# A change to a kernel

A Trainium2 kernel in raw Bass. Each change is traced through the code before it is run; then its result is given, and at the end why.

## The inputs

From the reference program:

~~~python
D_MODEL = 1024
BATCH = 1
SEQ = 256
DEPTH = 2
GRID_W = 64
CTX_LEN = 256
EPS = 1e-6
F_FLOOR = 1e-20
N_MOD = 6
HG_WIDTH = 512
HG_HEADS = 4
HG_DIM = HG_WIDTH // HG_HEADS
CHUNK = 16
SC_WIDTH = 512
SC_HALF = SC_WIDTH // 2
CONV_W = 3
IN_COLS = 5 * HG_WIDTH + 3 * SC_WIDTH
SPLITS = tuple(HG_WIDTH * i for i in range(1, 6)) + (5 * HG_WIDTH + SC_WIDTH, 5 * HG_WIDTH + 2 * SC_WIDTH)
PEER_HEADS = 8
PEER_QDIM = 256
PEER_HALF = PEER_QDIM // 2
N_KEYS = 128
N_EXPERTS = N_KEYS * N_KEYS
PEER_TOPK = 16
PEER_BLOCK = 128
DEPTH_2 = 4
N_MIXERS = 3
N_META = 16
NORM_EPS = 1e-6
FOX_HEADS = 16
FOX_HEAD_DIM = D_MODEL // FOX_HEADS
FOX_Q_BLOCK = 128
FOX_IN = 4 * D_MODEL + FOX_HEADS
GLA_HEADS = 4
GLA_DK = D_MODEL // 2 // GLA_HEADS
GLA_DV = D_MODEL // GLA_HEADS
GLA_GATE_RANK = 16
GLA_GATE_NORMALIZER = 16.0
GLA_CHUNK = 64
GLA_QK = GLA_HEADS * GLA_DK
GLA_V = GLA_HEADS * GLA_DV
GLA_IN = 2 * GLA_QK + 2 * GLA_V + GLA_GATE_RANK
GDN_HEADS = 8
GDN_DK = 128
GDN_DV = 128
def setup_inputs(seed=0):
    out = dict(first_inputs(seed))
    for name, value in second_inputs(seed + 1).items():
        if name != "x":
            out[name + "_2"] = value
    return out
def setup_inputs(seed=0):
    import zlib
    import numpy as np
    out = dict(_drawn_inputs(seed))
    spreads = {}
    factors = {'ctx': 2.673,
     'c_ctx': 3.692,
     'fox_q_gain_2': 8.0,
     'fox_k_gain_2': 8.0,
     'gla_o_gain_2': 4.93,
     'gdn_o_gain_2': 7.38}
    for name, (base, spread) in spreads.items():
        noise = np.random.default_rng([zlib.crc32(name.encode()), seed]).standard_normal(out[name].shape)
        drawn = base * np.exp(spread * noise) if base else spread * noise
        out[name] = __import__('jax').numpy.asarray(drawn.astype(out[name].dtype))
    for name, factor in factors.items():
        out[name] = (out[name] * factor).astype(out[name].dtype)
    return out
~~~

## The kernel

This version passes the check below. Parts that the changes do not touch are left out, as marked.

~~~python
import numpy as np
from collections import namedtuple
from contextlib import ExitStack, contextmanager
import concourse.bass as bass
from concourse import mybir
from concourse.alu_op_type import AluOpType as ALU
F32 = mybir.dt.float32
F32R = mybir.dt.float32r
I32 = mybir.dt.int32
U32 = mybir.dt.uint32
ACT = mybir.ActivationFunctionType
AX = mybir.AxisListType.X
P = 128
D = 1024
KD = D // P
EPS = 1e-6
SEQ = 256
TWO = 2 * SEQ
DEPTH = 2
HG_HEADS = 4
GRID_W = 64
PEER_HEADS = 8
TOPK = 16
N_KEYS = 128
SEL = PEER_HEADS * TOPK
LEVELS = 7
META = 16
T2 = META + SEQ
TILES2 = ((0, 128), (128, 128), (256, 16))
FOX_HEADS = 16
DK_FOX = 64
GDN_HEADS = 8
D_FF = 2816
KF = D_FF // P
# ... lines 35 to 37 left out
NEG = -1e30
SMALL = {}
def small_columns():
    at = 0
    for name, n in (("c_ctx", KD), ("c", KD), ("b_mod", DEPTH * 48), ("norm1_g", DEPTH * KD),
                    ("norm2_g", DEPTH * KD), ("conv_w", DEPTH * 12), ("lb_logits", DEPTH * 8),
                    ("final_g", KD), ("norm_mix_2", 4 * KD), ("norm_ffn_2", 4 * KD),
                    ("fox_q_gain_2", 2), ("fox_k_gain_2", 2), ("gla_b_alpha_2", 4),
                    ("gla_o_gain_2", 2), ("gdn_conv_w_2", 96), ("gdn_o_gain_2", 1)):
        SMALL[name] = (at, n)
        at += n
    return at
N_SMALL = small_columns()
# ... lines 51 to 58 stand in the diff
N_CONST = const_columns()
def constants():
    c = np.zeros((P, N_CONST), np.float32)
    def put(name, value):
        a, n = CONST[name]
        c[:, a:a + n] = value
    i = np.arange(P)
# ... lines 66 to 72 stand in the diff
    fwd = np.zeros((P, LEVELS, P), np.float32)
    for l in range(LEVELS):
        m = 1 << l
        same = (i[:, None] // (2 * m)) == (i[None, :] // (2 * m))
        left = (i // m) % 2 == 0
        fwd[:, l] = same & left[:, None] & ~left[None, :]
        both[:, l] = same & (left[:, None] != left[None, :])
# ... lines 80 to 86 stand in the diff
    def __init__(self, nc):
        self.nc, self.stages, self.used, self.done = nc, 0, 0, 0
@contextmanager
def stage(k, name, signals):
    k.stages += 1
    sems = [k.nc.alloc_semaphore(f"{name}_{s}_{k.stages}") for s in signals.split()]
    with k.nc.Block(no_gpsimd_drain=True) as block:
        yield block, namedtuple("Signals", signals)(*sems)
    if sems:
        k.nc.clear_and_free_semaphores(sems)
    k.nc.all_engine_barrier()
def sbuf(k, es, name, shape, dtype=F32):
    k.stages += 1
    return es.enter_context(k.nc.sbuf_tensor(f"{name}_{k.stages}", shape, dtype))
# ... lines 101 to 109 left out
def plan_weights(a):
    units = []
    def chunks(w, order):
        for c in order:
            units.append((w[c], w.shape[-1]))
    for l in range(DEPTH):
        chunks(a.w_mod[l], range(48))
    for l in range(DEPTH):
        chunks(a.w_in[l], range(32))
        chunks(a.w_out[l], range(8))
        chunks(a.peer_wq[l], range(16))
    for i in range(4):
        kind, j = i % 3, i // 3
        w_in, extra, w_out = {0: (a.fox_w_in_2, a.fox_w_f, a.fox_w_out_2), 1: (a.gla_w_in_2, a.gla_w_a, a.gla_w_out_2),
                              2: (a.gdn_w_in_2, a.gdn_w_ab, a.gdn_w_out_2)}[kind]
        chunks(w_in[j], range(w_in.shape[1]))
        chunks(extra[j], range(extra.shape[1]))
# ... lines 127 to 135 left out
def load_unit(k, sp, u):
    if u < len(k.units):
        src, n = k.units[u]
        sp.dma_start(k.ring[:, u % RING, 0:n], src).then_inc(k.landed[u % RING], 16)
class Norm:
# ... lines 141 to 146 left out
        self.total = sbuf(k, es, "total", [P, T])
        self.rstd = self.total
        self.bank = k.bank[BANKS - 1][:, 0:T]
# ... lines 150 to 154 left out
    def act_root(self, act, s):
        act.wait_ge(s.sum, 1)
        act.activation(self.rstd[:, :], self.bank, ACT.Ln, scale=1.0 / D, bias=self.k.eps[:, 0:1]).then_inc(s.logged, 1)
        act.wait_ge(s.logged, 1)
        act.activation(self.rstd[:, :], self.rstd[:, :], ACT.Exp, scale=-0.5).then_inc(s.root, 1)
# ... lines 160 to 166 left out
    def pe_sum(self, pe, s):
        pe.wait_ge(s.added, KD - 1)
        pe.matmul(self.bank, self.k.ones, self.total[:, :], start=True, stop=True).then_inc(s.sum, 1)
    def dve_add(self, dve, s):
        for c in range(1, KD):
# ... lines 172 to 174 left out
            dve.tensor_tensor(self.total[:, :], self.sq[:, 0, :] if c == 1 else self.total[:, :], self.sq[:, c, :],
                              ALU.add).then_inc(s.added, 1)
# ... lines 177 to 191 left out
        def _(act):
            norm.act_squares(act, s)
            norm.act_root(act, s)
        @block.tensor
        def _(pe):
            norm.pe_sum(pe, s)
        @block.vector
        def _(dve):
            norm.dve_add(dve, s)
            for c in range(KD):
                norm.dve_scale(dve, s, c)
def project(k, name, outs, x, evict, by=None, extra="", finish=None, split_x=None, norm=None, tables=False):
# ... lines 204 to 206 left out
    before = k.done
    k.done += n_units
    KT, T = x.shape[1], x.shape[2]
# ... lines 210 to 213 left out
    with ExitStack() as es, stage(k, name, signals) as (block, s):
        if split_x is None:
            high, low = (sbuf(k, es, n, [P, KT, T], F32R) for n in ("x_high", "x_low"))
        else:
            high, low = split_x
# ... lines 219 to 226 left out
        def _(sp):
            for u in range(n_units):
                sp.wait_ge(s.w_low, u + 1)
                load_unit(k, sp, first + u + RING)
        @block.tensor
        def _(pe):
            if norm is not None:
                norm.pe_sum(pe, s)
            for u, (c, j) in enumerate(unit_of):
                n, m, t0, nt = outs[c]
                if j == 0 and c >= BANKS:
                    old = c - BANKS
                    pe.wait_ge(took[by(old)], sum(by(i) == by(old) for i in range(old + 1)))
                pe.wait_ge(s.w_low, u + 1)
                slot = u % SPLIT
                for i in range(min(KD, KT - j * KD)):
# ... lines 243 to 245 left out
                    cols = slice(i * m, i * m + P)
# ... lines 247 to 264 left out
        def _(act):
# ... lines 266 to 268 left out
            def begin(first_units):
# ... lines 270 to 274 left out
                if split_x is None:
                    for t in range(KT):
# ... lines 277 to 279 left out
                        act.copy(high[:, t, :], x[:, t, :]).then_inc(s.x_high, 1)
# ... lines 281 to 305 left out
def copy(k, eng, out, in_):
    if eng is k.nc.scalar:
        return eng.copy(out, in_)
    return eng.tensor_copy(out, in_)
# ... lines 310 to 313 left out
        def _(pe):
            for g, group in enumerate(groups):
                if g >= BANKS:
                    pe.wait_ge((s.act_took, s.dve_took)[g % 2], (g - BANKS) // 2 + 1)
                for i, (out, in_) in enumerate(group):
                    m, n = in_.shape
                    last = pe.transpose(k.bank[g % BANKS][0:n, i * P:i * P + m], in_, k.ident[0:m, 0:m])
                last.then_inc(s.turned, 1)
# ... lines 322 to 330 left out
        def _(act):
            take(act, 0, s.act_took)
        @block.vector
        def _(dve):
            take(dve, 1, s.dve_took)
def modulation(k):
    with ExitStack() as es:
        cond = sbuf(k, es, "cond", [P, KD, 2])
        parts = sbuf(k, es, "parts", [P, KD, 2, 2], F32R)
        with stage(k, "cond", "done high") as (block, s):
            @block.scalar
            def _(act):
                act.activation(cond[:, :, 0], k.small("c_ctx"), ACT.Silu)
                act.activation(cond[:, :, 1], k.small("c"), ACT.Silu).then_inc(s.done, 1)
                act.wait_ge(s.done, 1)
                act.copy(parts[:, :, 0, :], cond[:, :, :]).then_inc(s.high, 1)
            @block.vector
            def _(dve):
                dve.wait_ge(s.high, 1)
                dve.tensor_tensor(parts[:, :, 1, :], cond[:, :, :], parts[:, :, 0, :].bitcast(F32), ALU.subtract)
# ... lines 351 to 353 left out
        with stage(k, "modulate", "w_high w_low took turned added multiplied") as (block, s):
            rows = sbuf(k, es, "rows", [4, 2, 4 * P])
            w_high, w_low = (sbuf(k, es, n, [P, 2, 4, D], F32R) for n in ("w_high", "w_low"))
            fold = k.const("fold")[0:4, :]
            @block.sync
            def _(sp):
                for u in range(n_units):
                    sp.wait_ge(s.w_low, u + 1)
                    load_unit(k, sp, u + RING)
# ... lines 363 to 398 left out
            def _(dve):
                def take(g):
                    dve.wait_ge(s.turned, g + 1)
                    l, c = divmod(4 * g, 48)
                    bias = k.small("b_mod")[:, 4 * g:4 * g + 4].unsqueeze(2).broadcast_to([P, 4, 2])
# ... lines 404 to 418 left out
        total = sbuf(k, es, "total", [P, 8])
# ... lines 420 to 440 left out
        def _(act):
            load_tables(act)
            act.wait_ge(s.subs, 2)
            act.activation(e[:, :, :], e[:, :, :], ACT.Exp).then_inc(s.exps, 1)
# ... lines 445 to 450 left out
        low = sbuf(k, es, "low", [P, 2, HG_HEADS, SEQ])
        high = sbuf(k, es, "high", [P, 2, HG_HEADS, SEQ])
        @block.scalar
        def _(act):
            for d in range(2):
                act.activation(high[:, d, :, :], z[:, d * HG_HEADS:(d + 1) * HG_HEADS, :], ACT.Sigmoid).then_inc(s.sig, 1)
            for d in range(2):
                act.activation(key[:, d, :, :], z[:, d * HG_HEADS:(d + 1) * HG_HEADS, :], ACT.Sigmoid, scale=-1.0).then_inc(s.keyed, 1)
            load_tables(act)
            for d in range(2):
                act.wait_ge(s.fed, d + 1)
                act.activation(low[:, d, :, :], low[:, d, :, :], ACT.Ln).then_inc(s.logs, 1)
                act.activation(high[:, d, :, :], high[:, d, :, :], ACT.Ln).then_inc(s.logs, 1)
        @block.gpsimd
        def _(pool):
            for d in range(2):
                pool.wait_ge(s.keyed, d + 1)
                up = k.upper[:, l, d * HG_HEADS:(d + 1) * HG_HEADS].unsqueeze(2).broadcast_to([P, HG_HEADS, SEQ])
                pool.tensor_tensor(key[:, d, :, :], key[:, d, :, :], up, ALU.mult)
# ... lines 470 to 495 left out
        steps = LEVELS + 2
        shape = lambda m: [P, HG_HEADS, SEQ // (2 * m), m]
# ... lines 498 to 508 left out
        def _(pool):
            for j in range(2, steps):
                if j >= 4:
                    pool.wait_ge(s.scaled, j - 2)
                differences(pool, j).then_inc(s.apart, 1)
        @block.scalar
        def _(act):
            act.activation(gate, gate, ACT.Silu)
            load_tables(act)
            for j in range(1, steps):
                if j == 1:
                    act.wait_ge(s.first_apart, 1)
                else:
                    act.wait_ge(s.apart, j - 1)
                act.activation(dif[:, j % 3, :, :, :], dif[:, j % 3, :, :, :], ACT.Exp).then_inc(s.decayed, 1)
# ... lines 524 to 580 left out
        def _(pool):
            conv.run(pool, s)
# ... lines 583 to 634 left out
        turned = sbuf(k, es, "turned", [P, 2, 2, HG_HEADS, P])
        @block.scalar
        def _(act):
            for h in range(HG_HEADS):
                act.activation(dec[:, 0, h, :], bc[:, 0, h, :], ACT.Exp, scale=-1.0, bias=bc[:, 0, h, SEQ - 1:SEQ])
            act.activation(dec[:, 1, :, :], bc[:, 1, :, :], ACT.Exp, scale=-1.0).then_inc(s.grown, 1)
# ... lines 641 to 675 left out
        order = Order(pool, s.conv)
# ... lines 677 to 694 left out
    t0, t1 = seqs[0] * SEQ, (seqs[-1] + 1) * SEQ
# ... lines 696 to 730 left out
SLOTS = 8
# ... lines 732 to 742 left out
def peer_experts(k, a, l, tiles, qr, hT):
# ... lines 744 to 749 left out
    with ExitStack() as es, stage(k, "experts", slots + " keys scored took step chosen spread grown weights dotted "
# ... lines 751 to 754 left out
        rows = sbuf(k, es, "rows", [P, SLOTS - 2, 2 * D])
# ... lines 756 to 759 left out
        where = sbuf(k, es, "where", [P, 2, TOPK], U32)
# ... lines 761 to 763 left out
        lowest = sbuf(k, es, "lowest", [P, 4])
        total = sbuf(k, es, "total", [P, 4])
# ... lines 766 to 780 left out
        def _(sp):
            sp.dma_start(keys[:, :, :], a.peer_subkeys[l]).then_inc(s.keys, 16)
        @block.gpsimd
        def _(pool):
            for n in range(N):
                i, e = divmod(n, SEL)
                if e % TOPK == 0:
                    pool.wait_ge(s.chosen, n // TOPK + 1)
                if n >= SLOTS:
                    pool.wait_ge(s.summed, n - SLOTS + 1)
                pool.indirect_dma_start(slot(n), None, table, bass.IndirectOffsetOnAxis(ap=expert[:, i % 2, e:e + 1], axis=0)
                                        ).then_inc(landed[n % SLOTS], 16)
# ... lines 793 to 828 left out
        def _(act):
# ... lines 830 to 834 left out
            def exps(g):
                act.wait_ge(s.spread, g + 1)
                act.activation(top[:, g % 4, :], top[:, g % 4, :], ACT.Exp, bias=lowest[:, g % 4:g % 4 + 1],
                               accum_out=total[:, g % 4:g % 4 + 1]).then_inc(s.grown, 1)
# ... lines 839 to 848 left out
            for pair in range(N // 2):
# ... lines 850 to 862 left out
                act.activation(gelu[:, pair % 4, :], products[:, i % 2, e:e + 2], ACT.Gelu).then_inc(s.gelu, 1)
                if e % TOPK == 0:
                    act.wait_ge(s.weights, g + 1)
                act.wait_ge(s.gelu, pair + 1)
# ... lines 867 to 869 left out
                for j in range(2):
# ... lines 871 to 873 left out
                    act.mul(diag[:, (n + j) % 4, :], k.ident, weighed[:, pair % 4, j:j + 1]).then_inc(s.diag, 1)
# ... lines 875 to 877 left out
        def _(dve):
            full = [P, TOPK, TOPK]
            steps = 0
            def choose(g):
                nonlocal steps
                i, h = divmod(g, PEER_HEADS)
                pair = lambda ap: [ap[:, c, :] for c in range(2)]
                dve.wait_ge(s.took, 4 * i + h // 2 + 1)
                values = [scores[:, c, :] for c in (2 * h, 2 * h + 1)]
                for kind in range(2):
                    if kind == 0:
                        sets = list(zip(values, pair(best), pair(where)))
                    else:
# ... lines 891 to 893 left out
                        dve.tensor_tensor(cand[:, :, :], best[:, 0, :].unsqueeze(2).broadcast_to(full),
                                          best[:, 1, :].unsqueeze(1).broadcast_to(full), ALU.add).then_inc(s.step, 1)
# ... lines 896 to 919 left out
                dve.tensor_scalar(lowest[:, g % 4:g % 4 + 1], top[:, g % 4, 0:1], -1.0, None, ALU.mult).then_inc(s.spread, 1)
                dve.tensor_scalar(part[:, 0, :], pos[:, :], 4, None, ALU.logical_shift_right)
                dve.tensor_scalar(part[:, 1, :], pos[:, :], TOPK - 1, None, ALU.bitwise_and).then_inc(s.step, 1)
# ... lines 923 to 929 left out
                iota = k.const("iota").unsqueeze(1).broadcast_to(full)
# ... lines 931 to 949 left out
                dve.scalar_tensor_tensor(out=expert[:, i % 2, h * TOPK:(h + 1) * TOPK], in0=index[:, 0, :], scalar=float(N_KEYS),
                                         in1=index[:, 1, :], op0=ALU.mult, op1=ALU.add).then_inc(s.chosen, 1)
            def weigh(g):
# ... lines 953 to 955 left out
                dve.reciprocal(total[:, g % 4:g % 4 + 1], total[:, g % 4:g % 4 + 1]).then_inc(s.step, 1)
# ... lines 957 to 960 left out
            def add_out(i):
                t = tiles[i]
                dve.wait_ge(s.turned, i + 1)
                cols = slice(t * P, (t + 1) * P)
# ... lines 965 to 1009 left out
def turn_values(k, name, values, v):
    transpose_chunks(k, name, [(v[0:n, i, c * P:(c + 1) * P], values[:, c, t0:t0 + n])
                               for i, (t0, n) in enumerate(TILES2) for c in range(KD)])
def head_norms(k, name, sets, ones, width, mean=True, gated=None):
    chunks = [(x, c) for x, _ in sets for c in range(KD)]
    with ExitStack() as es, stage(k, name, "squares summed logged root normed") as (block, s):
        sq = sbuf(k, es, "sq", [P, len(chunks), T2])
        rstd = sbuf(k, es, "rstd", [P, len(chunks), T2])
        @block.scalar
        def _(act):
            load_tables(act)
            for n, (x, c) in enumerate(chunks):
                act.activation(sq[:, n, :], x[:, c, :], ACT.Square).then_inc(s.squares, 1)
            for n in range(len(chunks)):
                act.wait_ge(s.summed, n + 1)
                act.activation(rstd[:, n, :], k.bank[n % BANKS][:, 0:T2], ACT.Ln, scale=1.0 / width if mean else 1.0,
                               bias=k.eps[:, 0:1]).then_inc(s.logged, 1)
            for n in range(0, len(chunks), 2):
                act.wait_ge(s.logged, n + 2)
                act.activation(rstd[:, n:n + 2, :], rstd[:, n:n + 2, :], ACT.Exp, scale=-0.5).then_inc(s.root, 1)
        @block.tensor
        def _(pe):
            for n in range(len(chunks)):
                pe.wait_ge(s.squares, n + 1)
                if n >= BANKS:
                    pe.wait_ge(s.logged, n - BANKS + 1)
                pe.matmul(k.bank[n % BANKS][:, 0:T2], ones, sq[:, n, :], start=True, stop=True).then_inc(s.summed, 1)
        @block.vector
        def _(dve):
            for n in range(0, len(chunks), 2):
                dve.wait_ge(s.root, n // 2 + 1)
                x, c = chunks[n]
                dve.scalar_tensor_tensor(out=x[:, c:c + 2, :], in0=x[:, c:c + 2, :], scalar=sets[n // KD][1], in1=rstd[:, n:n + 2, :],
                                         op0=ALU.mult, op1=ALU.mult).then_inc(s.normed, 1)
            if gated is not None:
                out, gate = gated
                dve.wait_ge(s.normed, len(chunks) // 2)
                dve.tensor_tensor(out, sets[0][0], gate, ALU.mult)
def fox(k, a, j, norm):
    H = k.H
    with ExitStack() as es:
        q = sbuf(k, es, "q", [P, KD, T2])
# ... lines 1052 to 1058 stand in the diff
                if c == 32:
                    return copy(k, eng, f[:, 0, :], bank[0:FOX_HEADS, 0:T2])
                return copy(k, eng, (q, kk, values, gate)[c // 8][:, c % 8, :], bank[:, 0:T2])
            project(k, "fox_in", [(1, P, 0, T2)] * 32 + [(1, FOX_HEADS, 0, T2)], H[:, :, 0:T2], evict, norm=norm)
            turn_values(k, "fox_values", values, v)
        gq, gk = k.small("fox_q_gain_2")[:, j:j + 1], k.small("fox_k_gain_2")[:, j:j + 1]
        with ExitStack() as es2, stage(k, "fox_gates", "order absd expd lned") as (block, s):
            tmp = sbuf(k, es2, "tmp", [FOX_HEADS, T2])
# ... lines 1067 to 1079 stand in the diff
                act.wait_ge(s.absd, 1)
                act.activation(tmp[:, :], tmp[:, :], ACT.Exp, scale=-1.0).then_inc(s.expd, 1)
                act.wait_ge(s.expd, 1)
                act.activation(tmp[:, :], tmp[:, :], ACT.Ln, bias=k.one[0:FOX_HEADS, 0:1]).then_inc(s.lned, 1)
                act.activation(gate[:, :, :], gate[:, :, :], ACT.Sigmoid)
        head_norms(k, "qk_norms", [(q[:, :, :], k.qgain[:, 0:1]), (kk[:, :, :], gk)], k.ones64, DK_FOX)
        fox_attention(k, q, kk, v, gate, f)
# ... lines 1087 to 1217 stand in the diff
    NH = 4
    with ExitStack() as es:
        q = sbuf(k, es, "q", [P, NH, T2])
        kk = sbuf(k, es, "k", [P, NH, T2])
        v = sbuf(k, es, "v", [P, 3, D])
        r = sbuf(k, es, "r", [P, KD, T2])
        low = sbuf(k, es, "low", [16, T2])
# ... lines 1225 to 1228 left out
        with ExitStack() as inner:
            values = sbuf(k, inner, "values", [P, KD, T2])
            def evict(eng, c, bank, s):
                if c == 24:
                    return copy(k, eng, low[:, :], bank[0:16, 0:T2])
                if c >= NH:
                    out = kk[:, c - NH, :] if c < 8 else values[:, c - 8, :] if c < 16 else r[:, c - 16, :]
                    return copy(k, eng, out, bank[:, 0:T2])
                if eng is k.nc.scalar:
# ... lines 1238 to 1241 left out
        with ExitStack() as es2, stage(k, "gla_gates", "made order ready expd lned") as (block, s):
# ... lines 1243 to 1245 left out
            def _(pool):
                pool.memset(att[:, :, :, :], 0.0)
            @block.tensor
            def _(pe):
                for h in range(NH):
                    last = pe.matmul(k.bank[h][:, 0:T2], alpha[:, h * P:(h + 1) * P], low[:, :], start=True, stop=True)
                last.then_inc(s.made, 1)
            @block.vector
            def _(dve):
                order = Order(dve, s.order)
                bias = k.small("gla_b_alpha_2")
# ... lines 1257 to 1270 left out
            def _(act):
                load_tables(act)
                act.wait_ge(s.ready, 1)
                act.activation(tmp[:, :, :], tmp[:, :, :], ACT.Exp, scale=-1.0).then_inc(s.expd, 1)
                act.wait_ge(s.expd, 1)
                act.activation(tmp[:, :, :], tmp[:, :, :], ACT.Ln, bias=k.one[:, 0:1]).then_inc(s.lned, 1)
        gla_attention(k, q, kk, b, att, r)
        with ExitStack() as es2, stage(k, "gla_mix", "mixed dve_took squares summed logged root") as (block, s):
# ... lines 1279 to 1281 left out
            def _(pe):
                for c in range(KD):
# ... lines 1284 to 1287 left out
                    last.then_inc(s.mixed, 1)
# ... lines 1289 to 1295 left out
            def _(act):
                for c in range(KD):
                    act.wait_ge(s.mixed, c + 1)
# ... lines 1299 to 1304 left out
                act.activation(rstd[:, :, :], rstd[:, :, :], ACT.Exp, scale=-0.5).then_inc(s.root, 1)
# ... lines 1306 to 1317 left out
def gla_attention(k, q, kk, b, att, gate):
    NH = 4
    whole, full_tiles = T2, 2 * P
    steps = [("diag", 0)] + [("level", l) for l in range(LEVELS)] + [("cross", 0), ("cross", 1)]
    with ExitStack() as es, stage(k, "gla_attend", "apart decayed scaled scored took order") as (block, s):
# ... lines 1323 to 1334 left out
        def blocks(j):
            kind, l = steps[j]
# ... lines 1337 to 1343 left out
        def _(pool):
            for j in range(1, len(steps)):
                view, middle, near, far = spans(*steps[j])
                if j >= 3:
                    pool.wait_ge(s.scaled, j - 1)
                out = dif[:, j % 2, :, :]
                pool.tensor_tensor(view(out, 0), middle(b[:, :, :]).broadcast_to(near), view(b[:, :, :], 0), ALU.subtract)
                pool.tensor_tensor(view(out, 1), view(b[:, :, :], 1), middle(b[:, :, :]).broadcast_to(far), ALU.subtract).then_inc(s.apart, 1)
# ... lines 1352 to 1363 left out
        def _(dve):
            order = Order(dve, s.order)
            def factors(j):
                if j >= 2:
                    dve.wait_ge(s.scored, j - 1)
# ... lines 1369 to 1378 left out
            def take(j):
                kind, l = steps[j]
                dve.wait_ge(s.scored, j + 1)
                for n, (i, t0, t1, m) in enumerate(blocks(j)):
                    data = banks(j)[n][0:m, :].rearrange("p (h t) -> p h t", h=NH)[:, :, 0:t1 - t0]
                    out = att[0:m, i, :, t0:t1]
                    if kind == "level":
                        mask = k.fwd[0:m, l, 0:t1 - t0].bitcast(I32).unsqueeze(1).broadcast_to([m, NH, t1 - t0])
# ... lines 1387 to 1391 left out
            def take_diag():
                dve.wait_ge(s.scored, 1)
                for n, (i, t0, t1, m) in enumerate(blocks(0)):
                    data = banks(0)[n][0:m, :].rearrange("p (h t) -> p h t", h=NH)[:, :, 0:t1 - t0]
                    mask = k.both[0:m, LEVELS, 0:t1 - t0].unsqueeze(1).broadcast_to([m, NH, t1 - t0])
# ... lines 1397 to 1418 left out
def gdn(k, a, norm):
    H = k.H
    NH = GDN_HEADS
    with ExitStack() as es:
        qkv = sbuf(k, es, "qkv", [P, 24, T2])
        gate = sbuf(k, es, "gate", [P, NH, T2])
        rows = sbuf(k, es, "rows", [NH, 6, T2])
        o = sbuf(k, es, "o", [P, NH, T2])
        with ExitStack() as es1:
# ... lines 1428 to 1441 left out
            def evict(eng, c, bank, s):
# ... lines 1443 to 1445 left out
                if eng is k.nc.scalar and 3 <= j <= 14:
                    eng.wait_ge(s.convolved, j - 2)
                    pair = qkv[:, 2 * j - 6:2 * j - 4, :]
# ... lines 1449 to 1471 left out
            def _(act):
                load_tables(act)
                act.activation(ea[:, :], k.gdn_ab[:, 0:1], ACT.Exp)
                act.wait_ge(s.ready, 1)
                act.activation(tmp[:, :], tmp[:, :], ACT.Exp, scale=-1.0).then_inc(s.expd, 1)
                act.wait_ge(s.expd, 1)
                act.activation(tmp[:, :], tmp[:, :], ACT.Ln, bias=k.one[0:NH, 0:1]).then_inc(s.lned, 1)
                act.activation(rows[:, 1, :], rows[:, 1, :], ACT.Sigmoid)
                act.activation(gate[:, :, :], gate[:, :, :], ACT.Silu)
# ... lines 1481 to 1486 left out
def gdn_tile(k, i, qkv, rows, state, o):
    NH = GDN_HEADS
    t0, n = TILES2[i]
    levels = LEVELS if n == P else 4
    cols = slice(t0, t0 + n)
    q, kk, v = (qkv[:, c * NH:(c + 1) * NH, cols] for c in range(3))
    G = 2
    with ExitStack() as es:
# ... lines 1495 to 1506 left out
        with ExitStack() as es1, stage(k, "gdn_a", "spread grown apart faded order made products turned") as (block, s):
# ... lines 1508 to 1514 left out
            def _(pe):
                for h in range(NH):
                    pick = k.ident[0:NH, h:h + 1]
                    at = slice((h % 4) * P, (h % 4) * P + n)
# ... lines 1519 to 1525 left out
                for h in range(NH):
                    at = slice((h % 4) * P, (h % 4) * P + n)
# ... lines 1528 to 1531 left out
                for h in range(NH):
                    at = slice((h % 4) * P, (h % 4 + 1) * P)
# ... lines 1534 to 1593 left out
            def _(pool):
                for j, (l, g) in enumerate(steps):
                    if j >= G:
                        pool.wait_ge(s.lower, j - G + 1)
                        if l == 1:
                            pool.wait_ge(s.took, j - G + 1)
                    mask = k.fwd[0:n, l, 0:n].unsqueeze(1).broadcast_to([n, 4, n])
                    pool.tensor_tensor(grp(UM, g), grp(U, g), mask, ALU.mult).then_inc(s.masked, 1)
# ... lines 1602 to 1627 left out
            def _(act):
                for j, (l, g) in enumerate(steps[G:], G):
                    act.wait_ge(s.lower, j + 1)
                    if j >= 2 * G:
                        act.wait_ge(s.twice, j - 2 * G + 1)
                    act.copy(grp(Z, g), bank4(g, n)[:, :, 0:n]).then_inc(s.copied, 1)
# ... lines 1634 to 1700 left out
        high, low = (sbuf(k, es, n, [P, KF, T2], F32R) for n in ("hidden_high", "hidden_low"))
        gate = sbuf(k, es, "gate", [P, 2, T2])
        hidden = sbuf(k, es, "hidden", [P, 2, T2])
        def make_high(act, j, s):
            act.wait_ge(s.dve_took, j + 1)
            act.copy(high[:, j, :], hidden[:, j % 2, :]).then_inc(s.high, 1)
        def make_low(dve, j, s):
            dve.wait_ge(s.high, j + 1)
            dve.tensor_tensor(low[:, j, :], hidden[:, j % 2, :], high[:, j, :].bitcast(F32), ALU.subtract).then_inc(s.low, 1)
# ... lines 1710 to 1731 left out
        def _(sp):
            sp.dma_start(k.Y[:, :, 0:META], a.meta).then_inc(s.loaded, 16)
            sp.wait_ge(s.loaded, 16)
# ... lines 1735 to 1741 left out
        before = norm("norm_mix_2", i)
# ... lines 1743 to 1749 left out
        both = sbuf(k, es, "both", [P, LEVELS + 1, P], I32)
# ... lines 1751 to 1761 left out
        k.qgain = sbuf(k, es, "qgain", [P, 1])
        k.eps = sbuf(k, es, "eps", [P, 1])
        k.one = sbuf(k, es, "one", [P, 1])
        k.bank = [es.enter_context(nc.psum_tensor(f"bank{i}", [P, 512], F32)) for i in range(BANKS)]
        k.small = lambda name: k.small_sb[:, SMALL[name][0]:SMALL[name][0] + SMALL[name][1]]
        k.const = lambda name: k.const_sb[:, CONST[name][0]:CONST[name][0] + CONST[name][1]]
        k.ident, k.ones, k.ones64, k.causal = (k.const(n) for n in ("ident", "ones", "ones64", "causal"))
        k.fwd = k.const("fwd").rearrange("p (l n) -> p l n", l=LEVELS)
        k.both = both
# ... lines 1771 to 1776 left out
            def _(sp):
                for dst, src in ((k.small_sb[:, :], a.small), (k.const_sb[:, :], a.const), (both[:, :, :], a.both),
                                 (k.fox_b[:, :], a.fox_b), (k.gdn_ab[:, :], a.gdn_ab), (k.alpha[:, :], a.gla_w_alpha2_2[0]), (k.X[:, :, :], a.tokens)):
                    sp.dma_start(dst, src).then_inc(s.loaded, 16)
                for u in range(RING):
                    load_unit(k, sp, u)
                sp.wait_ge(s.loaded, 16 * 7)
            @block.vector
            def _(dve):
                dve.memset(k.eps[:, :], EPS)
                dve.memset(k.one[:, :], 1.0)
# ... lines 1788 to 1798 left out
        def _(sp):
            sp.dma_start(out, src).then_inc(k.stored, 16)
            sp.wait_ge(k.stored, 16)
def features(v):
    return np.asarray(v).reshape(-1, P).T
def weights(w, cols=None):
# ... lines 1805 to 1819 left out
    for name, (at, n) in SMALL.items():
# ... lines 1821 to 1823 left out
    const, both = constants()
# ... lines 1825 to 1857 left out
~~~

## The check

Each version is built for the chip and then run in the instruction-level simulator with its race detector on. The run must end, and the outputs must be finite and agree with the reference within bounds. A version can fail by a data race, a semaphore race, a deadlock, NaN or inf, wrong values, a read of memory that it has not written, or a refusal by the build. The simulator fills memory that was never written with NaN and refuses most reads of bytes that still belong to an earlier tile.

## Change 1, to the kernel above

~~~diff
--- before.py
+++ after.py
@@ -51,8 +51,8 @@
 CONST = {}
 def const_columns():
     at = 0
-    for name, n in (("ident", P), ("ones", P), ("ones64", P), ("causal", 3 * P), ("decay_incl", P),
-                    ("decay_strict", P), ("fwd", LEVELS * P), ("iota", TOPK), ("pick", FOX_HEADS), ("fold", 2)):
+    for name, n in (("ident", P), ("ones", P), ("ones64", P), ("causal", 3 * P), ("causal_last", T2), ("pick2", FOX_HEADS), ("decay_incl", P),
+                    ("decay_strict", P), ("fwd", LEVELS * P), ("iota", TOPK), ("fold", 2)):
         CONST[name] = (at, n)
         at += n
     return at
@@ -66,7 +66,9 @@
     put("ident", np.eye(P))
     put("ones", 1.0)
     put("ones64", (i[:, None] // 64) == (i[None, :] // 64))
-    put("causal", np.concatenate([np.zeros((P, 2 * P)), np.where(i[None, :] > i[:, None], NEG, 0.0)], 1))
+    put("causal", np.concatenate([np.zeros((P, 2 * P)), np.where(i[None, :] > i[:, None], -NEG, 0.0)], 1))
+    put("causal_last", np.where(np.arange(T2)[None, :] > 2 * P + (i % 32)[:, None], -NEG, 0.0))
+    put("pick2", sum((i[:, None] == np.arange(FOX_HEADS)[None, :] + r) for r in (0, 32, 64, 96)))
     put("decay_incl", np.where(i[:, None] > i[None, :], NEG, 0.0))
     put("decay_strict", np.where(i[:, None] < i[None, :], 1.0, 0.0))
     both = np.zeros((P, LEVELS + 1, P), np.int32)
@@ -80,7 +82,6 @@
     both[:, LEVELS] = np.eye(P)
     put("fwd", fwd.reshape(P, -1))
     put("iota", np.arange(TOPK)[None, :])
-    put("pick", sum((i[:, None] == np.arange(FOX_HEADS)[None, :] + r) for r in (0, 64)))
     put("fold", (i[:, None] % 2) == np.arange(2)[None, :])
     return c, both.reshape(P, -1)
 class Program:
@@ -1052,7 +1053,7 @@
         kk = sbuf(k, es, "k", [P, KD, T2])
         v = sbuf(k, es, "v", [P, 3, D])
         gate = sbuf(k, es, "gate", [P, KD, T2])
-        f = sbuf(k, es, "f", [FOX_HEADS, 3, T2])
+        f = sbuf(k, es, "f", [FOX_HEADS, 2, T2])
         with ExitStack() as inner:
             values = sbuf(k, inner, "values", [P, KD, T2])
             def evict(eng, c, bank, s):
@@ -1067,13 +1068,12 @@
             @block.vector
             def _(dve):
                 order = Order(dve, s.order)
-                order(dve.tensor_scalar(k.qgain[:, 0:1], gq, DK_FOX ** -0.5, None, ALU.mult))
+                order(dve.tensor_scalar(k.qgain[:, 0:1], gq, -(DK_FOX ** -0.5), None, ALU.mult))
                 order(dve.tensor_scalar(f[:, 0, :], f[:, 0, :], k.fox_b[:, j:j + 1], None, ALU.add))
                 dve.scalar_tensor_tensor(out=tmp[:, :], in0=f[:, 0, :], scalar=-1.0, in1=f[:, 0, :], op0=ALU.mult, op1=ALU.max).then_inc(s.absd, 1)
                 dve.wait_ge(s.lned, 1)
                 order(dve.scalar_tensor_tensor(out=f[:, 0, :], in0=f[:, 0, :], scalar=0.0, in1=tmp[:, :], op0=ALU.min, op1=ALU.subtract))
                 order(dve.tensor_tensor_scan(f[:, 1, :], k.ones[0:FOX_HEADS, 0:1].broadcast_to([FOX_HEADS, T2]), f[:, 0, :], 0.0, ALU.mult, ALU.add))
-                order(dve.tensor_scalar(f[:, 2, :], f[:, 1, :], -1.0, None, ALU.mult))
             @block.scalar
             def _(act):
                 load_tables(act)
@@ -1087,131 +1087,190 @@
     project_residual_2(k, "fox_out", H[:, :, 0:T2])
 def fox_attention(k, q, kk, v, gate, f):
     H = k.H
-    steps = [(h, i) for h in range(FOX_HEADS) for i in range(3)]
+    steps = []
+    for g in range(4):
+        steps += [("last", g)] + [("head", 4 * g + j) for j in range(4)]
     NS = len(steps)
-    with ExitStack() as es, stage(k, "attention", "rows picked scored maxed negated exped rcp normed turned copied mixed gated") as (block, s):
-        sc = sbuf(k, es, "sc", [P, 3, T2])
-        pr = sbuf(k, es, "pr", [P, 3, T2])
-        pT = sbuf(k, es, "pT", [P, 2, 3, T2])
-        mx = sbuf(k, es, "mx", [P, 3])
-        nmx = sbuf(k, es, "nmx", [P, 3])
-        total = sbuf(k, es, "total", [P, 3])
-        inv = sbuf(k, es, "inv", [P, 3])
-        rows_q = sbuf(k, es, "rows_q", [80, T2])
-        rows_k = sbuf(k, es, "rows_k", [80, T2])
-        picked = sbuf(k, es, "picked", [80, 2, T2])
-        @block.sync
-        def _(sp):
-            sp.wait_ge(s.rows, 2)
-            sp.dma_start(rows_q[0:FOX_HEADS, :], f[:, 1, :]).then_inc(s.rows, 16)
-            sp.dma_start(rows_k[64:80, :], f[:, 2, :]).then_inc(s.rows, 16)
+    heads_to = [sum(kind == "head" for kind, _ in steps[:n + 1]) for n in range(NS)]
+    lasts_to = [sum(kind == "last" for kind, _ in steps[:n + 1]) for n in range(NS)]
+    with ExitStack() as es, stage(k, "attention", "cleared ends_high ends_low high low rows scored lowest exped rcp normed turned copied mixed gated") as (block, s):
+        q_high, q_low = (sbuf(k, es, n, [P, KD, 2 * P], F32R) for n in ("q_high", "q_low"))
+        end_high, end_low = (sbuf(k, es, n, [P, KD, P], F32R) for n in ("end_high", "end_low"))
+        k_high, k_low = (sbuf(k, es, n, [P, KD, T2], F32R) for n in ("k_high", "k_low"))
+        c_rows = sbuf(k, es, "c_rows", [P, T2], F32R)
+        pick = sbuf(k, es, "pick", [P, FOX_HEADS], F32R)
+        pick_last = sbuf(k, es, "pick_last", [P, 4 * P], F32R)
+        sc = sbuf(k, es, "sc", [P, 3, 384])
+        pr = sbuf(k, es, "pr", [P, 3, 384])
+        pT = sbuf(k, es, "pT", [P, 2, 384])
+        pL = sbuf(k, es, "pL", [P, 2, 384])
+        least = sbuf(k, es, "least", [P, 3, 2])
+        total = sbuf(k, es, "total", [P, 3, 2])
+        inv = sbuf(k, es, "inv", [P, 3, 2])
+        def parts(n):
+            if steps[n][0] == "head":
+                return [(slice(0, 128), 256), (slice(128, 384), 128)]
+            return [(slice(0, T2), None)]
+        def end_of(j):
+            return slice((j % 2) * DK_FOX, (j % 2 + 1) * DK_FOX), slice(j // 2, KD, 2), slice(32 * j, 32 * j + META)
         @block.gpsimd
         def _(pool):
-            pool.memset(rows_q[:, :], 1.0).then_inc(s.rows, 1)
-            pool.memset(rows_k[:, :], 1.0).then_inc(s.rows, 1)
-            pool.wait_ge(s.rows, 34)
-            for h in range(FOX_HEADS):
-                if h >= 2:
-                    pool.wait_ge(s.scored, 3 * (h - 1))
-                pool.tensor_tensor(picked[:, h % 2, :], rows_q[:, :], k.const("pick")[0:80, h:h + 1].broadcast_to([80, T2]),
-                                   ALU.mult).then_inc(s.picked, 1)
+            for ap in (end_high, end_low):
+                pool.tensor_copy(ap[:, :, :], k.causal[:, 0:P].unsqueeze(1).broadcast_to([P, KD, P])).then_inc(s.cleared, 1)
+            pool.tensor_copy(c_rows[:, :], k.causal[:, 0:1].broadcast_to([P, T2])).then_inc(s.cleared, 1)
+            pool.tensor_copy(pick_last[:, :], k.causal[:, 0:1].broadcast_to([P, 4 * P])).then_inc(s.cleared, 1)
         def score(pe, n):
-            h, i = steps[n]
-            t0, nq = TILES2[i]
-            nk = t0 + nq
-            lo = (h % 2) * DK_FOX
+            kind, h = steps[n]
+            bank = k.bank[n % 3]
             if n >= 3:
-                pe.wait_ge(s.maxed, n - 2)
-            bank = k.bank[n % 3][0:nq, 0:nk]
-            pe.matmul(bank, q[lo:lo + DK_FOX, h // 2, t0:t0 + nq], kk[lo:lo + DK_FOX, h // 2, 0:nk], start=True, stop=False)
-            pe.wait_ge(s.picked, h + 1)
-            pe.matmul(bank, picked[:, h % 2, t0:t0 + nq], rows_k[:, 0:nk], start=False, stop=True).then_inc(s.scored, 1)
+                pe.wait_ge(s.lowest, n - 2)
+            if kind == "last":
+                pe.wait_ge(s.low, 4 * (h + 1))
+                if n == 0:
+                    pe.wait_ge(s.ends_low, 4)
+                for c in (2 * h, 2 * h + 1):
+                    for i, (qq, kx) in enumerate(((end_high, k_high), (end_high, k_low), (end_low, k_high))):
+                        pe.matmul(bank[:, 0:T2], qq[:, c, :], kx[:, c, :], start=(c == 2 * h and i == 0), stop=False)
+                if n == 0:
+                    pe.wait_ge(s.rows, 4)
+                pe.matmul(bank[:, 0:T2], pick_last[:, h * P:(h + 1) * P], c_rows[:, :], start=False, stop=True).then_inc(s.scored, 1)
+                return
+            own = slice((h % 2) * DK_FOX, (h % 2 + 1) * DK_FOX)
+            for t0, nk in ((0, P), (P, 2 * P)):
+                out = bank[:, t0:t0 + nk]
+                for i, (qq, kx) in enumerate(((q_high, k_high), (q_high, k_low), (q_low, k_high))):
+                    pe.matmul(out, qq[own, h // 2, t0:t0 + P], kx[own, h // 2, 0:nk], start=(i == 0), stop=False)
+                last = pe.matmul(out, pick[own, h:h + 1].broadcast_to([DK_FOX, P]), c_rows[own, 0:nk], start=False, stop=True)
+            last.then_inc(s.scored, 1)
         def turn(pe, n):
-            h, i = steps[n]
-            t0, nq = TILES2[i]
+            kind, h = steps[n]
             pe.wait_ge(s.normed, n + 1)
             if n >= 2:
                 pe.wait_ge(s.copied, n - 1)
-            for j in range(i + 1):
-                k0, nk = TILES2[j]
-                last = pe.transpose(k.bank[3 + n % 2][0:nk, j * P:j * P + nq], pr[0:nq, n % 3, k0:k0 + nk], k.ident[0:nq, 0:nq])
+            bank = k.bank[3 + n % 2]
+            cuts = (0, 128, 256) if kind == "head" else (0, 128, 256)
+            for j, k0 in enumerate(cuts):
+                nk = P if kind == "head" else TILES2[j][1]
+                last = pe.transpose(bank[0:nk, j * P:(j + 1) * P], pr[:, n % 3, k0:k0 + nk], k.ident)
             last.then_inc(s.turned, 1)
-        def mix(pe, h):
-            pe.wait_ge(s.copied, 3 * h + 3)
+        def mix(pe, n):
+            kind, h = steps[n]
+            if kind == "last":
+                return
+            pe.wait_ge(s.copied, n + 1)
             if h % 2 == 0 and h >= 4:
                 pe.wait_ge(s.gated, h // 2 - 1)
             lo = (h % 2) * DK_FOX
-            for j, (k0, nk) in enumerate(TILES2):
-                last = pe.matmul(k.bank[5 + (h // 2) % 2][lo:lo + DK_FOX, k0:T2], v[0:nk, j, h * DK_FOX:(h + 1) * DK_FOX],
-                                 pT[0:nk, h % 2, j, k0:T2], start=(j == 0), stop=(j == 2))
+            bank = k.bank[5 + (h // 2) % 2]
+            vv = lambda j: v[0:TILES2[j][1], j, h * DK_FOX:(h + 1) * DK_FOX]
+            t = pT[:, h % 2, :]
+            pe.matmul(bank[lo:lo + DK_FOX, 0:2 * P], vv(0), t[:, 0:2 * P], start=True, stop=False)
+            pe.matmul(bank[lo:lo + DK_FOX, P:2 * P], vv(1), t[:, 2 * P:3 * P], start=False, stop=True)
+            for j in range(3):
+                nk = TILES2[j][1]
+                at = j * P + 32 * (h % 4)
+                last = pe.matmul(bank[lo:lo + DK_FOX, 2 * P:T2], vv(j), pL[0:nk, (h // 4) % 2, at:at + META], start=(j == 0), stop=(j == 2))
             last.then_inc(s.mixed, 1)
         @block.tensor
         def _(pe):
+            pe.wait_ge(s.cleared, 4)
             for n in range(NS + 3):
                 if n < NS:
                     score(pe, n)
                 if 2 <= n < NS + 2:
                     turn(pe, n - 2)
-                if n >= 3 and (n - 3) % 3 == 2:
-                    mix(pe, (n - 3) // 3)
+                if n >= 3:
+                    mix(pe, n - 3)
         @block.vector
         def _(dve):
+            def make_low(c):
+                for x, high, low in ((q, q_high, q_low), (kk, k_high, k_low)):
+                    dve.wait_ge(s.high, 2 * c + (1 if x is q else 2))
+                    n = low.shape[2]
+                    dve.tensor_tensor(low[:, c, :], x[:, c, 0:n], high[:, c, :].bitcast(F32), ALU.subtract).then_inc(s.low, 1)
+            dve.wait_ge(s.cleared, 4)
+            for j in range(4):
+                dve.wait_ge(s.ends_high, j + 1)
+                own, chunks, cols = end_of(j)
+                dve.tensor_tensor(end_low[own, chunks, cols], q[own, chunks, 2 * P:T2], end_high[own, chunks, cols].bitcast(F32),
+                                  ALU.subtract).then_inc(s.ends_low, 1)
+            make_low(0)
+            make_low(1)
+            dve.wait_ge(s.rows, 2)
+            for row in (32, 96):
+                dve.tensor_tensor(c_rows[row:row + FOX_HEADS, :], f[:, 1, :], c_rows[0:FOX_HEADS, :].bitcast(F32),
+                                  ALU.subtract).then_inc(s.rows, 1)
             for n in range(NS + 3):
                 if n < NS:
-                    h, i = steps[n]
-                    t0, nq = TILES2[i]
-                    nk = t0 + nq
                     b = n % 3
                     dve.wait_ge(s.scored, n + 1)
                     if n >= 3:
                         dve.wait_ge(s.exped, n - 2)
-                    dve.tensor_tensor_reduce(sc[0:nq, b, 0:nk], k.bank[n % 3][0:nq, 0:nk],
-                                             k.causal[0:nq, 2 * P - t0:2 * P - t0 + nk], 1.0, NEG, ALU.add, ALU.max,
-                                             mx[0:nq, b:b + 1]).then_inc(s.maxed, 1)
+                    for i, (cols, mask) in enumerate(parts(n)):
+                        if mask is None:
+                            allowed = k.const("causal_last")
+                        else:
+                            allowed = k.causal[:, mask:mask + cols.stop - cols.start]
+                        last = dve.tensor_tensor_reduce(sc[:, b, cols], k.bank[b][:, cols], allowed, 1.0, -NEG, ALU.add, ALU.min,
+                                                        least[:, b, i:i + 1])
+                    last.then_inc(s.lowest, 1)
+                if n < NS and n % 5 in (2, 3) and n // 5 < 3:
+                    make_low(2 * (n // 5) + n % 5)
                 if 1 <= n <= NS:
                     m = n - 1
-                    i = steps[m][1]
-                    t0, nq = TILES2[i]
-                    nk = t0 + nq
                     b = m % 3
                     dve.wait_ge(s.exped, m + 1)
-                    dve.reciprocal(inv[0:nq, b:b + 1], total[0:nq, b:b + 1]).then_inc(s.rcp, 1)
-                if n < NS:
-                    b, nq = n % 3, TILES2[steps[n][1]][1]
-                    dve.wait_ge(s.maxed, n + 1)
-                    dve.tensor_scalar(nmx[0:nq, b:b + 1], mx[0:nq, b:b + 1], -1.0, None, ALU.mult).then_inc(s.negated, 1)
-                if 1 <= n <= NS:
-                    b = m % 3
-                    nq = TILES2[i][1]
+                    np_ = len(parts(m))
+                    dve.reciprocal(inv[:, b, 0:np_], total[:, b, 0:np_]).then_inc(s.rcp, 1)
                     dve.wait_ge(s.rcp, m + 1)
-                    dve.tensor_scalar(pr[0:nq, b, 0:nk], pr[0:nq, b, 0:nk], inv[0:nq, b:b + 1], None, ALU.mult).then_inc(s.normed, 1)
-                if n >= 3 and (n - 3) % 6 == 5:
-                    pair = (n - 3) // 6
+                    for i, (cols, _) in enumerate(parts(m)):
+                        last = dve.tensor_scalar(pr[:, b, cols], pr[:, b, cols], inv[:, b, i:i + 1], None, ALU.mult)
+                    last.then_inc(s.normed, 1)
+                if n >= 3 and steps[n - 3][0] == "head" and steps[n - 3][1] % 2 == 1:
+                    pair = steps[n - 3][1] // 2
                     dve.wait_ge(s.mixed, 2 * pair + 2)
                     dve.tensor_tensor(H[:, pair, 0:T2], k.bank[5 + pair % 2][:, 0:T2], gate[:, pair, :], ALU.mult).then_inc(s.gated, 1)
         @block.scalar
         def _(act):
+            def make_high(c):
+                act.copy(q_high[:, c, :], q[:, c, 0:2 * P]).then_inc(s.high, 1)
+                act.copy(k_high[:, c, :], kk[:, c, :]).then_inc(s.high, 1)
+            act.wait_ge(s.cleared, 4)
+            for j in range(4):
+                own, chunks, cols = end_of(j)
+                act.copy(end_high[own, chunks, cols], q[own, chunks, 2 * P:T2]).then_inc(s.ends_high, 1)
+            make_high(0)
+            make_high(1)
+            act.copy(pick_last[0:48, :].rearrange("p (h n) -> p h n", n=32), k.const("pick2")[0:48, :].unsqueeze(2).broadcast_to([48, FOX_HEADS, 32]))
+            act.copy(pick[:, :], k.const("pick2"))
+            for row in (0, 64):
+                act.copy(c_rows[row:row + FOX_HEADS, :], f[:, 1, :]).then_inc(s.rows, 1)
             for n in range(NS + 2):
                 if n < NS:
-                    i = steps[n][1]
-                    t0, nq = TILES2[i]
-                    nk = t0 + nq
                     b = n % 3
-                    act.wait_ge(s.negated, n + 1)
+                    act.wait_ge(s.lowest, n + 1)
                     if n >= 3:
                         act.wait_ge(s.turned, n - 2)
-                    act.activation(pr[0:nq, b, 0:nk], sc[0:nq, b, 0:nk], ACT.Exp, bias=nmx[0:nq, b:b + 1],
-                                   accum_out=total[0:nq, b:b + 1]).then_inc(s.exped, 1)
+                    for i, (cols, _) in enumerate(parts(n)):
+                        last = act.activation(pr[:, b, cols], sc[:, b, cols], ACT.Exp, scale=-1.0, bias=least[:, b, i:i + 1],
+                                              accum_out=total[:, b, i:i + 1])
+                    last.then_inc(s.exped, 1)
+                if n < NS and n % 5 in (1, 2) and n // 5 < 3:
+                    make_high(2 * (n // 5) + 1 + n % 5)
                 if n >= 2:
                     m = n - 2
-                    h, i = steps[m]
-                    t0, nq = TILES2[i]
+                    kind, h = steps[m]
                     act.wait_ge(s.turned, m + 1)
-                    if i == 0 and h >= 2:
-                        act.wait_ge(s.mixed, h - 1)
-                    for j in range(i + 1):
-                        nk = TILES2[j][1]
-                        last = act.copy(pT[0:nk, h % 2, j, t0:t0 + nq], k.bank[3 + m % 2][0:nk, j * P:j * P + nq])
+                    bank = k.bank[3 + m % 2]
+                    if kind == "head":
+                        if h >= 2:
+                            act.wait_ge(s.mixed, h - 1)
+                        last = act.copy(pT[:, h % 2, :], bank[:, 0:384])
+                    else:
+                        if h >= 2:
+                            act.wait_ge(s.mixed, 4 * (h - 1))
+                        act.copy(pL[:, h % 2, 0:256], bank[:, 0:256])
+                        last = act.copy(pL[0:META, h % 2, 256:384], bank[0:META, 256:384])
                     last.then_inc(s.copied, 1)
 def gla(k, a, norm):
     H = k.H
~~~

### Trace

1. Hunks in order.
- Constants: adds `causal_last` (272 columns) and `pick2` (rows h, h+32, h+64, h+96), drops `pick`. The `causal` mask becomes +1e30.
- `f` shrinks to 2 planes, `f[:, 2, :]` goes, and `k.qgain` is negated.
- `fox_attention`: 20 steps (per group one "last", four "head"). New F32R buffers `q_high/low`, `end_high/low`, `k_high/low`, `c_rows`, `pick`, `pick_last`, new `pL`, `least`. New semaphores `cleared ends_high ends_low high low lowest`. The sync block goes. Banks 0-2 score, 3-4 transpose, 5-6 mix.

2. Do the signs hold? With q negated, the bank holds -q·k + c[key]: `pick` selects high and low rows of `c_rows`. The dropped c[query] term is constant per row and cancels in softmax. The min-reduce gives `least`, and `Exp, scale=-1.0, bias=least` gives exp(least - sc), at most 1; masked entries give 0. Other uses of `k.causal` may lie in lines left out.

3. Do masks and shapes match? Head tile 0: bank columns 0:128, mask `causal[:, 256:384]`, triangular. Tile 1: columns 128:384, mask `causal[:, 128:384]`, 128 zeros then the triangle, for keys 0:256. For "last", output row 32j+r is query 256+r of head 4g+j; `causal_last` masks keys above 256 + (i % 32). Rows r ≥ 16 have a zero query, finite scores, and `mix` reads only `at:at + META`. `end_of(1)` fills partitions 64:128, chunks 1::2 sliced from `j // 2` = 0: chunks 0, 2, 4, 6, so head 4g+1 in chunk 2g. `end_of(2)` gives partitions 0:64, chunks 1, 3, 5, 7: head 4g+2. Consistent. `pick_last` column block h·128 covers heads 4h..4h+3, rows 0:16 and 32:48.

4. Do accumulation groups clash? In `score`, tile 0's group ends before tile 1's `start=True` clears bank bits; the Trainium skill (PSUM — Partial Sum Buffer) says bits clear, data stay. In `mix`, the second matmul adds on columns 128:256, set by the first; the `j == 0` start at column 256 follows. Odd heads write other quadrants. Values survive.

5. Are the counts on `s.high` and `s.low` met? ScalarE runs `make_high` 0, 1 up front, then c = 2, 3 at n = 1, 2; 4, 5 at n = 6, 7; 6, 7 at n = 11, 12. VectorE runs `make_low` c = 2, 3 at n = 2, 3; up to 6, 7 at n = 12, 13. `score(5)` needs `s.low` ≥ 8, reached at VectorE n = 3, which needs `scored` 4 and `high` 8 (ScalarE n = 2, needing `lowest` 3). `score(15)` needs 16, given at n = 13. No cycle. Heads 4g..4g+3 use chunks 2g, 2g+1, covered by the wait of the preceding "last".

6. Can different increments meet a wait on `s.rows`? ScalarE adds 2, then VectorE adds 2 only after `dve.wait_ge(s.rows, 2)`. So 2 means both ScalarE copies and 4 means all four. The unsignalled `pick_last` and `pick` copies precede the first ScalarE increment on a queue the PSUM page calls strict FIFO; TensorE reads them after `pe.wait_ge(s.rows, 4)`. ScalarE and VectorE write over GpSimd's zeros after `cleared` 4.

7. Is the `c_rows` subtract legal? Inputs `f[:, 1, :]` and `c_rows[0:16]` both start at partition 0; the output starts at 32 or 96. The Trainium skill (VectorE: DVE Perf Modes) gives the refusal for differing start partitions of SBUF inputs, which match here. `end_low` inputs both start at `own`. The second subtract reads rows 0:16 and writes 96:112; the first wrote 32:48: disjoint. On ScalarE writing partition 64 from partition 0, the Trainium skill does not say.

8. Is the F32R use legal? Every F32R operand is written by a copy or subtract with F32R output, GpSimd's included. `pe.matmul(out, pick[own, h:h + 1].broadcast_to([DK_FOX, P]), ...)` has a zero-step stationary; free sizes 128, 256, 272 are even; outputs span 128 partitions. On zero-step or 64-row F32R stationaries the pages of the skill give no rule, so the builder's verdict stays open.

9. Row tiles in one bank? Within a head step all matmuls use `own`. Bank reuse at n+3 waits `s.lowest, n - 2`, which follows `scored`. `mix` uses rows from partition 0 with 128 rows, then 16 rows for j = 2 into the same columns, as the earlier loop did in one group. With odd head h following even head in the same bank, the quadrants differ. No conflict is forced by the printed lines.

10. Buffer reuse. `sc[b]`, `least[b]`: VectorE waits `exped` n-2, step n-3's reads done. `pr[b]`, `total[b]` at ScalarE n: `turned` n-2 implies `normed` of step n-3, after its `rcp`. `inv[b]` rewritten at m+3: VectorE waited `exped` m+4, which follows `turned` m+1, hence `normed` m+1. Removal of `negated` is covered by `act.wait_ge(s.lowest, n + 1)`. Banks 3/4: `turn(n)` waits `copied` n-1, step n-2 copied.

11. `pT` and `pL`. Head h waits `mixed` h-1, so head h-2 has left `pT[:, h % 2]`. "last" g = 2 waits `mixed` 4, heads 0-3 done with `pL[:, 0]`; g = 3 waits 8. `mix(n)` waits `copied` n+1, covering its group's "last". Cycle test: ScalarE's copy of step m = 3 (head 2) needs `mixed` 1, from `mix(1)` at TensorE trip 4, needing `copied` 2, given at ScalarE trip 3. Closed.

12. Unwritten reads? For "last", transpose j = 2 writes `bank[0:16, 256:384]`; ScalarE copies only `bank[0:META, 256:384]`, and `mix` reads `pL[0:16]` for j = 2. `pr` columns 0:272 are written. `c_rows` rows outside the four blocks hold zeros. The gated read `[:, 0:T2]` has both halves written after `mixed` 2·pair+2.

13. Gating. Pair 0 is step 2, gated at VectorE trip 5, needing `mixed` 2 from TensorE trip 5; `mix` of head 4 (step 6, trip 9) needs `gated` 1. Pair 7 is step 19, trip 22, the last of `range(23)`. Bank 5 is read while head 2 or 3 writes bank 6.

14. Space per partition. New: 16384 + 8192 + 17408 + 1088 + 64 + 2048 + 9216 + 6144 + 72 = 60616 bytes, against about 17450 before; constants grow 1088, `f` shrinks 1088. `values` (8704) is freed first. Ring, `X`, `Y` and `H` sizes are left out, so no total can be formed; `project` in this layer holds 17408 for `x_high/low` plus weight halves, and `head_norms` 34816.

15. Weighing. No certain fault appears. Open risks are SBUF room, the builder's view of the zero-step F32R stationary, and precision. The riskiest new access is TensorE's read of `pick`, `pick_last` and `c_rows`, closed by `pe.wait_ge(s.rows, 4)`. The forecast is a pass, with a build refusal the likeliest alternative.

Verdict before the run: it passes the check (chance of passing: 62 in 100).

### Result

The version passed the check. It also gave the right result on a Trainium2 chip.

## Why change 1 passed

A near version failed with a data race:

~~~text
PsumBankConflict: PSUM bank conflict (core 0): PE WRITE(bank0) and the earlier PE WRITE(bank0) both use PSUM bank 0, partitions 0-31, and nothing orders them: the earlier instruction is PE instruction #6095 and engine PE is only synchronized with PE instructions through #6092. PSUM collision: two Tensor Engine matmuls from different row tiles (stationary operands at SBUF partitions 0 and 64, tiling mode 64x128) write the same PSUM bank quadrant (partitions 0-127 and 0-127) without ordering. The PE array runs different row tiles of one tiling mode concurrently; on trn2 this is NRT error 1004 (PSUM_COLLISION) at 4 or more fp32 columns per matmul and silently wrong sums at 1-2 columns.
[cut]
~~~

From that version to this one (the hunks that bear on the fault; 3 others are left out):

~~~diff
--- before.py
+++ after.py
@@ -69,5 +69,5 @@
     put("causal", np.concatenate([np.zeros((P, 2 * P)), np.where(i[None, :] > i[:, None], -NEG, 0.0)], 1))
     put("causal_last", np.where(np.arange(T2)[None, :] > 2 * P + (i % 32)[:, None], -NEG, 0.0))
-    put("pick2", sum((i[:, None] == np.arange(FOX_HEADS)[None, :] + r) for r in (0, 32)))
+    put("pick2", sum((i[:, None] == np.arange(FOX_HEADS)[None, :] + r) for r in (0, 32, 64, 96)))
     put("decay_incl", np.where(i[:, None] > i[None, :], NEG, 0.0))
     put("decay_strict", np.where(i[:, None] < i[None, :], 1.0, 0.0))
@@ -1098,7 +1098,7 @@
         end_high, end_low = (sbuf(k, es, n, [P, KD, P], F32R) for n in ("end_high", "end_low"))
         k_high, k_low = (sbuf(k, es, n, [P, KD, T2], F32R) for n in ("k_high", "k_low"))
-        c_rows = sbuf(k, es, "c_rows", [48, T2], F32R)
-        pick = sbuf(k, es, "pick", [48, FOX_HEADS], F32R)
-        pick_last = sbuf(k, es, "pick_last", [48, 4 * P], F32R)
+        c_rows = sbuf(k, es, "c_rows", [P, T2], F32R)
+        pick = sbuf(k, es, "pick", [P, FOX_HEADS], F32R)
+        pick_last = sbuf(k, es, "pick_last", [P, 4 * P], F32R)
         sc = sbuf(k, es, "sc", [P, 3, 384])
         pr = sbuf(k, es, "pr", [P, 3, 384])
@@ -1118,5 +1118,6 @@
             for ap in (end_high, end_low):
                 pool.tensor_copy(ap[:, :, :], k.causal[:, 0:P].unsqueeze(1).broadcast_to([P, KD, P])).then_inc(s.cleared, 1)
-            pool.tensor_copy(c_rows[0:32, :], k.causal[0:32, 0:1].broadcast_to([32, T2])).then_inc(s.cleared, 1)
+            pool.tensor_copy(c_rows[:, :], k.causal[:, 0:1].broadcast_to([P, T2])).then_inc(s.cleared, 1)
+            pool.tensor_copy(pick_last[:, :], k.causal[:, 0:1].broadcast_to([P, 4 * P])).then_inc(s.cleared, 1)
         def score(pe, n):
             kind, h = steps[n]
@@ -1128,11 +1129,9 @@
                 if n == 0:
                     pe.wait_ge(s.ends_low, 4)
-                for j in range(4):
-                    own = slice((j % 2) * DK_FOX, (j % 2 + 1) * DK_FOX)
-                    c = 2 * h + j // 2
+                for c in (2 * h, 2 * h + 1):
                     for i, (qq, kx) in enumerate(((end_high, k_high), (end_high, k_low), (end_low, k_high))):
-                        pe.matmul(bank[:, 0:T2], qq[own, c, :], kx[own, c, :], start=(j == 0 and i == 0), stop=False)
+                        pe.matmul(bank[:, 0:T2], qq[:, c, :], kx[:, c, :], start=(c == 2 * h and i == 0), stop=False)
                 if n == 0:
-                    pe.wait_ge(s.rows, 2)
+                    pe.wait_ge(s.rows, 4)
                 pe.matmul(bank[:, 0:T2], pick_last[:, h * P:(h + 1) * P], c_rows[:, :], start=False, stop=True).then_inc(s.scored, 1)
                 return
@@ -1142,5 +1141,5 @@
                 for i, (qq, kx) in enumerate(((q_high, k_high), (q_high, k_low), (q_low, k_high))):
                     pe.matmul(out, qq[own, h // 2, t0:t0 + P], kx[own, h // 2, 0:nk], start=(i == 0), stop=False)
-                last = pe.matmul(out, pick[:, h:h + 1].broadcast_to([48, P]), c_rows[:, 0:nk], start=False, stop=True)
+                last = pe.matmul(out, pick[own, h:h + 1].broadcast_to([DK_FOX, P]), c_rows[own, 0:nk], start=False, stop=True)
             last.then_inc(s.scored, 1)
         def turn(pe, n):
@@ -1198,6 +1197,8 @@
             make_low(0)
             make_low(1)
-            dve.wait_ge(s.rows, 1)
-            dve.tensor_tensor(c_rows[32:48, :], f[:, 1, :], c_rows[0:FOX_HEADS, :].bitcast(F32), ALU.subtract).then_inc(s.rows, 1)
+            dve.wait_ge(s.rows, 2)
+            for row in (32, 96):
+                dve.tensor_tensor(c_rows[row:row + FOX_HEADS, :], f[:, 1, :], c_rows[0:FOX_HEADS, :].bitcast(F32),
+                                  ALU.subtract).then_inc(s.rows, 1)
             for n in range(NS + 3):
                 if n < NS:
@@ -1241,7 +1242,8 @@
             make_high(0)
             make_high(1)
-            act.copy(pick_last[:, :].rearrange("p (h n) -> p h n", n=32), k.const("pick2")[0:48, :].unsqueeze(2).broadcast_to([48, FOX_HEADS, 32]))
-            act.copy(pick[:, :], k.const("pick2")[0:48, :])
-            act.copy(c_rows[0:FOX_HEADS, :], f[:, 1, :]).then_inc(s.rows, 1)
+            act.copy(pick_last[0:48, :].rearrange("p (h n) -> p h n", n=32), k.const("pick2")[0:48, :].unsqueeze(2).broadcast_to([48, FOX_HEADS, 32]))
+            act.copy(pick[:, :], k.const("pick2"))
+            for row in (0, 64):
+                act.copy(c_rows[row:row + FOX_HEADS, :], f[:, 1, :]).then_inc(s.rows, 1)
             for n in range(NS + 2):
                 if n < NS:
~~~

The rule that decides the case: two TensorE matmuls from different row tiles of one tiling mode may not write the same PSUM bank quadrant unordered. The message states it, and so does the Trainium skill (PSUM — Partial Sum Buffer).

The near version's "last" step looped `for j in range(4)` with `qq[own, c, :]`, alternating stationary partitions 0 and 64, all into `bank[:, 0:T2]` on 128 partitions. That matches the message: bank0, operands at partitions 0 and 64, mode 64x128. The pair is likely the turn from j = 0 to j = 1 at step 0.

The passing version contracts all 128 rows: `pe.matmul(bank[:, 0:T2], qq[:, c, :], kx[:, c, :], ...)`. Heads stay apart because `end_high` and `end_low` are zero outside the blocks of `end_of(j)`. `pick_last` and `c_rows` grow to 128 zero-filled rows, so the closing matmul uses the full array too.

The head-step matmuls on `qq[own, h // 2, ...]` stand in both versions. Each step keeps one `own`, neighbouring steps use different banks, and reuse waits on `pe.wait_ge(s.lowest, n - 2)`. The decay matmul now follows with `pick[own, h:h + 1]` and `c_rows[own, 0:nk]`, which needs the copies at rows 64 and 96. Its earlier 48-row form from partition 0 would likely conflict for odd heads (not run).

The trace in hindsight. Step 9 asked the deciding question and closed it for head steps, but never tested the "last" step's matmuls, where the near version failed. Step 15 named the `s.rows` read as riskiest instead.

False step:
- Step 3: `end_of(1)` chunks "1::2"; the slice is `slice(0, 8, 2)`, as its own list 0, 2, 4, 6 shows.



Steps 2 and 14 rested on left-out lines. The result settles SBUF room, the zero-step F32R stationary, the partition-64 copy and precision.

To carry over. Where a change packs several heads into one PSUM bank, list the stationary operand's start partition and row count for every matmul into that bank. Matmuls from different row tiles of one tiling mode may not write the same bank quadrant unordered: separate banks, a wait or an explicit drain between them, or a full 128-row contraction over zero-padded operands cures it.
